# Two-layer gated-mixer trunk with a feed-forward block and top-2 expert mixture

A Trainium2 kernel in raw Bass, and a series of changes to it. Each change is traced through the code, then its result is given.

The kernel runs two mixer layers with a dense feed-forward block, then a mixture-of-experts block as a run-time loop over `n_items` items (8 to 13), each with up to 96 token slots of one expert. SP streams each item's weights as 84 halves through a ring of 21 slots in `mem`; `moe_in` tells PE that a half has landed and `half_used` tells SP that it may be overwritten. PE accumulates gate products in banks 0 and 1, up products in banks 2 and 3 (those of the last step in banks 0 and 1 too), and down products and scatters in banks 4 to 7. ACT and DVE turn these banks into activations and residual updates, and DVE also computes the row numbers by which Pool fetches the next item's tokens from `hn_rows`. Every engine runs its own stream, and only explicit semaphore waits order one against another.

## The inputs

The reference program's inputs, by name, type and shape:

~~~text
x: float32 [1, 256, 1024]
ln1_g: float32 [2, 1024]
w_in: float32 [2, 1024, 5136]
w_a2: float32 [2, 16, 256]
b_a: float32 [2, 256]
conv_w: float32 [2, 3, 512]
gla_norm_g: float32 [2, 128]
w_branch: float32 [2, 2, 512, 1024]
w_out: float32 [2, 1024, 1024]
ln2_g: float32 [2, 1024]
ffn_w_gate: float32 [1, 1024, 2816]
ffn_w_up: float32 [1, 1024, 2816]
ffn_w_down: float32 [1, 2816, 1024]
w_router: float32 [1, 1024, 8]
moe_w_gate: float32 [1, 8, 1024, 3584]
moe_w_up: float32 [1, 8, 1024, 3584]
moe_w_down: float32 [1, 8, 3584, 1024]
final_g: float32 [1024]
~~~

## The kernel

This version passes the check below. Parts that the changes do not touch are left out, as marked.

~~~python
from contextlib import ExitStack
import numpy as np
import concourse.bass as bass
from concourse import mybir
F32 = mybir.dt.float32
F32R = mybir.dt.float32r
I32 = mybir.dt.int32
F16 = mybir.dt.float16
ALU = mybir.AluOpType
ACT = mybir.ActivationFunctionType
AX = mybir.AxisListType
P = 128
D = 1024
SEQ = 256
TB = SEQ // P
KT = D // P
DEPTH = 2
CONV = 512
CB = CONV // P
TAPS = 3
HEADS = 4
DK = 64
DV = 128
KW = HEADS * DK
VW = HEADS * DV
HP = HEADS // 2
RANK = 16
TAU = 16.0
L = 64
NCH = SEQ // L
FF = 2816
NE = 8
TOPK = 2
FFE = 3584
EPS = 1e-6
LEVELS = [32, 16, 8, 4, 2, 1]
NL = len(LEVELS)
CHUNK = 2048
PIECE = CHUNK // 2
R = 6
H = 6
C_X, C_GB, C_GC = 0, CONV, 2 * CONV
C_Q = 3 * CONV
C_K = C_Q + KW
C_V = C_K + KW
C_GO = C_V + VW
C_AL = C_GO + VW
C_GA = C_AL + RANK
C_GBR = C_GA + D
WIN = ([("q", C_Q), ("k", C_K), ("v0", C_V), ("v1", C_V + 256), ("xc0", C_X), ("xc1", C_X + 256),
# ... lines 51 to 53 left out
MIX_CHUNKS = 1 + len(WIN) + 4 + 4
MIX_PIECES = 2 * MIX_CHUNKS
UNIT_NAMES = (["alow"] + [w[0] for w in WIN] + [f"ya{n}" for n in range(4)] + [f"yb{n}" for n in range(4)]
              + [f"wo{n}" for n in range(4)])
UNIT = {name: n for n, name in enumerate(UNIT_NAMES)}
UNIT_PIECES = {"alow": 2, **{w[0]: 4 + 2 * n for n, w in enumerate(WIN)}, "ya0": 44, "ya1": 44, "ya2": 46, "ya3": 46,
               "yb0": 48, "yb1": 48, "yb2": 50, "yb3": 50, "wo0": 56, "wo1": 56, "wo2": 58, "wo3": 58}
N_TURNED = 10
STEPS = FF // 256
FFN_PIECES = 6 * STEPS
WIDTH = [1024, 1024, 1024, 512]
OFF = [0, 1024, 2048, 3072]
ESTEPS = len(WIDTH)
LAST = ESTEPS - 1
PART = [w // P for w in WIDTH]
G_AT = [0, 16, 40, 64]
U_AT = [8, 24, 48]
D_AT = [32, 56, 72, 80]
HALF = CHUNK // 2
ITEM_HALVES = 84
RM = 21
W_HALVES = 9
MOE_AT = [R * CHUNK + HALF * p for p in range(W_HALVES)] + [CHUNK + HALF * p for p in range(10)] + [0, HALF]
def loaded(n):
    if G_AT[LAST] <= n < D_AT[LAST - 1]:
        return 2 * (n % 2 == 0)
    return 1
SLOTS = 96
GROUPS = SLOTS // 32
LV = (SEQ - 1) // SLOTS
EXTRA = (SEQ * TOPK) // (SLOTS + 1)
MAX_ITEMS = NE + EXTRA
QUARTERS = 4
QW = D // QUARTERS
MIX_BASE = [0, MIX_PIECES + FFN_PIECES]
FFN_BASE = MIX_PIECES
MOE_BASE = 2 * MIX_PIECES + FFN_PIECES
assert sum(WIDTH) == FFE and ITEM_HALVES % RM == 0 and MOE_BASE // 2 % R == MOE_AT[W_HALVES] // CHUNK
K_ID, K_PW = 0, 128
K_BASE = K_PW + HEADS
K_TRI, K_ONE, K_IOTA, K_RESET = (K_BASE + P * n for n in range(4))
K_LVL = K_RESET + SEQ
K_REV = K_LVL + (NL + 1) * L
K_EID = K_REV + NE
K_END = K_EID + NE
K_ROW = K_END
K_SLOT = K_ROW + SEQ
K_ALL = K_SLOT + GROUPS
def constants():
# ... lines 103 to 116 left out
    c[:, K_ROW:K_ROW + SEQ] = QUARTERS * np.arange(SEQ)[None, :] + a[:, None] // 32
    c[:, K_SLOT:K_SLOT + GROUPS] = 32 * np.arange(GROUPS)[None, :] + a[:, None] % 32 + 1
    return c
def trunk(nc, x_d, ln1_d, w_in_d, w_a2_d, small_d, gla_g_d, w_br_d, w_out_d, ln2_d, fg_d, fu_d, fd_d,
          w_r_d, eg_d, eu_d, ed_d, fin_d, const_d, out_d):
    with ExitStack() as ctx:
        def sb(name, shape, dt=F32):
            return ctx.enter_context(nc.sbuf_tensor(name, shape, dt))
        def sem(name):
            return ctx.enter_context(nc.semaphore(name))
        bank = [ctx.enter_context(nc.psum_tensor(f"bank{n}", [P, 512], F32)) for n in range(8)]
        WORK = 16904
        mem = sb("mem", [P, R * CHUNK + WORK])
        def raw(slot, first=0, size=CHUNK):
            if isinstance(slot, int):
                return mem[:, slot * CHUNK + first:slot * CHUNK + first + size]
            return mem[:, bass.ds(slot * CHUNK + first, size)]
        w_hi = sb("w_hi", [P, H, PIECE], F32R)
        w_lo = sb("w_lo", [P, H, PIECE], F32R)
        const = sb("const", [P, K_END])
        x = sb("x", [P, TB, D])
        gain = sb("gain", [P, D])
# ... lines 139 to 147 left out
        KEYS = MAX_ITEMS + 1
        LATE = W_HALVES * HALF + 3 * 768
        KEY_AT = LATE + SEQ // 2
        FETCH_AT = KEY_AT + KEYS * SEQ // 2
        hn_rows = nc.dram_tensor("hn_rows", (SEQ * QUARTERS, QW), F32, kind="Internal").ap()
        key_cols = nc.dram_tensor("key_cols", (KEYS, SEQ), F16, kind="Internal").ap()
# ... lines 154 to 157 left out
        def carve(at, *shape):
            n = int(np.prod(shape))
            flat = mem[:, R * CHUNK + at:R * CHUNK + at + n]
            if len(shape) == 1:
                return flat
            names = "abcd"[:len(shape)]
            spec = f"p ({' '.join(names)}) -> p {' '.join(names)}"
            return flat.rearrange(spec, **dict(zip(names, shape)))
# ... lines 166 to 172 left out
        u = carve(9216, CB, SEQ + 2)
        cv = carve(10248, CB, SEQ)
        kd = carve(9216, TB, HP, P)
        st = carve(9728, NCH - 1, HP, DV)
        sc = carve(10496, TB, HEADS, L)
        bb, zz, la = carve(11272, HP, SEQ), carve(11784, HP, SEQ), carve(12296, HP, SEQ)
        eb = la
        al = carve(10248, SEQ)
        KEPT = WORK - 4096
        assert KEPT >= max(R * CHUNK, 12808)
        hn = carve(KEPT, TB, D)
        gate = carve(KEPT, 2, KT, SEQ)
        sg = carve(KEPT + 2048, 512)
        hf = carve(KEPT + 2560, 2, 512)
        rt = carve(KEPT + 3584, 512)
        lt = hf[0:NE, 0, 0:SEQ]
        ex = carve(W_HALVES * HALF, GROUPS, KT, 32)
        eh = [carve(W_HALVES * HALF + 768 * n, 768) for n in (1, 2)]
        key_line = carve(LATE, SEQ // 2)[0:KEYS, :].bitcast(F16)
        key_rows = carve(KEY_AT, KEYS * SEQ // 2).bitcast(F16).rearrange("p (i t) -> p i t", i=KEYS)
        fetched = carve(FETCH_AT, GROUPS * QW)
        slot_const = carve(FETCH_AT + GROUPS * QW, SEQ + GROUPS)
        row_of, slot_of = slot_const[:, 0:SEQ], slot_const[:, SEQ:SEQ + GROUPS]
        assert FETCH_AT + GROUPS * QW + SEQ + GROUPS <= KEPT + 2048
        row_sum = rt[:, 0:GROUPS * SEQ // 2].bitcast(F16).rearrange("p (g t) -> p g t", g=GROUPS)
        row_f, row_i = rt[:, 384:384 + GROUPS], rt[:, 388:388 + GROUPS].bitcast(I32)
        assert GROUPS * SEQ // 2 <= 384
        msg = carve(KEPT + 2048, 768)
        mhf = carve(KEPT + 2816, 768)
        def mixed(n, h):
            return bank[n][:, :].rearrange("p (g h n) -> p g h n", g=2, h=2)[:, :, h, :]
        def moe_half(n, size=1):
            at = MOE_AT[n % RM]
            return mem[:, at:at + size * HALF]
        small = sb("small", [P, DEPTH, CB * TAPS + HP])
        wa2 = sb("wa2", [RANK, DEPTH, KW])
        glag = sb("glag", [P, DEPTH, DV])
        ss = sb("ss", [P, 2 * TB])
        ms = sb("ms", [P, TB])
        rs = sb("rs", [P, TB])
        oss = sb("oss", [P, TB, HEADS])
        ors = sb("ors", [P, TB, HEADS])
        keys = sb("keys", [P, TB, MAX_ITEMS + 1])
        gates = sb("gates", [P, TB, MAX_ITEMS + 1])
        items = sb("items", [P, 1 + MAX_ITEMS], I32)
        ident = const[:, K_ID:K_ID + P]
        ones = const[:, K_ONE:K_ONE + P]
        params_in = sem("params_in")
        base_in, mix_in = sem("base_in"), sem("mix_in")
# ... lines 222 to 224 left out
        moe_in = [sem(f"moe_in{n}") for n in range(RM)]
        half_used = sem("half_used")
        hi_done, lo_done, piece_used = sem("hi_done"), sem("lo_done"), sem("piece_used")
        turned = sem("turned")
# ... lines 229 to 252 left out
        perm_done, gather_full, ex_done, pt_done = (sem(n) for n in (
            "perm_done", "gather_full", "ex_done", "pt_done"))
        keys_turned, keys_copied = sem("keys_turned"), sem("keys_copied")
        hn_out, keys_out, keys_in, rows_sum, rows_done, fetch_in = (sem(n) for n in (
            "hn_out", "keys_out", "keys_in", "rows_sum", "rows_done", "fetch_in"))
        esg_done, ehf_done, eh_done = (sem(n) for n in ("esg_done", "ehf_done", "eh_done"))
        ey_h, ey_l, scat_full, scat_done = (sem(n) for n in (
            "ey_h", "ey_l", "scat_full", "scat_done"))
        stored = sem("stored")
        def turns(ap, parts=2):
            return ap.rearrange("p (b a) -> p a b", b=parts)
        def unturned(ap, blocks=1):
            return ap.rearrange("p (m a b) -> p m b a", m=blocks, b=2)
        def own(ap, t):
            return ap.rearrange("p (a b) -> p a b", b=TB)[:, :, t]
        def halves(ap):
            return ap.rearrange("p m (b a) -> p m b a", b=2)
        def later(ap, size):
            return ap.rearrange("p (n s m) -> p n s m", s=2, m=size)[:, :, 1, :]
# ... lines 272 to 282 left out
        NORM_TURNED = [N_TURNED * (n // 2) + 6 * (n % 2) for n in range(4)]
        block = ctx.enter_context(nc.Block())
        @block.sync
        def _(sp):
            def load(c, src, wait=None):
                if wait is not None:
                    sp.wait_ge(lo_done, wait)
                elif c >= R:
                    sp.wait_ge(lo_done, 2 * (c - R) + 2)
                dst = raw(c % R).rearrange("p (k n) -> p k n", k=src.shape[1])
                sp.dma_start(dst, src).then_inc(raw_in[c % R], 16)
            def rows(w, k0, nk, c0, ncol):
                return w[k0 * P:(k0 + nk) * P, c0:c0 + ncol].rearrange("(k p) n -> p k n", p=P)
            def load_gain(n, src):
                if n:
                    sp.wait_ge(hn_done, 4 * n)
                sp.dma_start(gain[:, :], src.partition_broadcast(P)).then_inc(gain_in, 16)
            for t in range(TB):
                sp.dma_start(x[:, t, :], x_d[0, t * P:(t + 1) * P, :]).then_inc(x_in[t], 16)
            sp.dma_start(const[:, 0:K_BASE], const_d[:, 0:K_BASE]).then_inc(base_in, 16)
            load_gain(0, ln1_d[0])
            load(0, rows(w_in_d[0], 0, KT, C_AL, 256))
# ... lines 305 to 307 left out
            load(2, rows(w_in_d[0], 0, KT, WIN[1][1], 256))
            sp.dma_start(const[:, K_BASE:K_END], const_d[:, K_BASE:K_END]).then_inc(params_in, 16)
            sp.dma_start(glag[:, :, :], gla_g_d.partition_broadcast(P)).then_inc(params_in, 16)
            sp.dma_start(wr_raw[:, :, :], w_r_d[0].rearrange("(k p) e -> p k e", p=P)).then_inc(params_in, 16)
# ... lines 312 to 347 left out
                def kn(w, k, nk, cols):
                    w = w[0].rearrange("e (k p) n -> e p k n", p=P)[bass.ds(e, 1), :, k:k + nk, cols]
                    return w.rearrange("m p k n -> (m p) k n")
                def put(n, src):
                    free(n)
                    sp.dma_start(moe_half(n).rearrange("p (k n) -> p k n", k=1), src).then_inc(moe_in[n % RM], 16)
# ... lines 354 to 370 left out
            def free_first(n):
                if n < W_HALVES:
                    sp.wait_ge(turned, N_TURNED + 6)
                elif n < RM:
                    sp.wait_ge(lo_done, 2 * (MOE_BASE // 2 - R + (n - W_HALVES) // 2) + 2)
                else:
                    sp.wait_ge(half_used, n - RM + 2)
            load_item(0, free_first)
            with sp.Fori(1, NE) as i:
                load_item(i, lambda n: sp.wait_ge(half_used, ITEM_HALVES * i + n - RM + 2))
            load_gain(4, fin_d)
            sp.wait_ge(routed, 1)
            n_items = sp.value_load(items[0:1, 0:1], min_val=NE, max_val=MAX_ITEMS)
            with sp.If(n_items > NE):
                with sp.Fori(NE, n_items) as i:
                    e = sp.value_load(items[0:1, bass.ds(i + 1, 1)], min_val=0, max_val=NE - 1)
                    load_item(e, lambda n: sp.wait_ge(half_used, ITEM_HALVES * i + n - RM + 2))
            for n in range(2 * TB):
                t, cols = n // 2, slice(512 * (n % 2), 512 * (n % 2) + 512)
# ... lines 390 to 393 left out
        def _(act):
            cur = [0]
            chain = [0]
            def step(ins):
                chain[0] += 1
                ins.then_inc(act_step, 1)
                act.wait_ge(act_step, chain[0])
# ... lines 401 to 410 left out
            def until(q):
                while cur[0] < min(q, MOE_BASE):
                    n = cur[0]
                    split(n)
                    cur[0] += 1
            def full(l, name):
                act.wait_ge(piece_used, MIX_BASE[l] + UNIT_PIECES[name])
                return bank[UNIT[name] % 4]
            def norm_squares(n, parts, done=0):
                for p in parts:
# ... lines 421 to 427 left out
                    nc.scalar.activation(hn[:, p // 2, cols], x[:, p // 2, cols], ACT.Square,
                                         accum_out=ss[:, p:p + 1]).then_inc(sq_done, 1)
            def norm_transposed(n, parts):
                for m in parts:
                    act.wait_ge(turned, NORM_TURNED[n] + m + 1)
                    nc.scalar.copy(xt_hi[:, 2 * m:2 * m + 2, :],
                                   bank[4 * (n % 2) + m][:, :].rearrange("p (k t) -> p k t", k=2)).then_inc(th_done, 1)
            for l in range(DEPTH):
                base = MIX_BASE[l]
                def after(chunk, base=base):
                    until(base + 2 * chunk + 2 + H)
# ... lines 439 to 510 left out
                if l == 0:
# ... lines 512 to 520 left out
                    with act.Fori(0, (STEPS - 1) // 2) as r:
                        for s in range(2):
                            first = q0 + 4 + 6 * s
                            def loop_split(lo, hi, first=first):
                                for n in range(lo, hi):
                                    q = first + H + n
                                    split(q, turn=16 * r + 16 * (q // 2 // R + 1), used=12 * r + q - H + 1)
                            loop_split(0, 2)
                            act.wait_ge(piece_used, 12 * r + first + 2)
                            nc.scalar.activation(sg[:, :], bank[0][:, :], ACT.Silu).then_inc(sg_done, 1)
                            loop_split(2, 4)
# ... lines 532 to 537 left out
            act.wait_ge(dif_done, 1)
            nc.scalar.activation(rt[:, 64:66], rt[:, 66:68], ACT.Exp).then_inc(pex_done, 1)
            def output_split(used):
                act.wait_ge(half_used, used)
                nc.scalar.copy(ys_hi[:, 0:512], bank[4][:, :]).then_inc(ey_h, 1)
                nc.scalar.copy(ys_hi[:, 512:768], bank[5][:, 0:256]).then_inc(ey_h, 1)
            act.wait_ge(routed, 1)
            n_items = act.value_load(items[0:1, 0:1], min_val=NE, max_val=MAX_ITEMS)
            with act.Fori(0, n_items) as i:
                def gate_silu(s):
                    act.wait_ge(half_used, ITEM_HALVES * i + G_AT[s] + 8 + 1)
                    if s:
                        act.wait_ge(ehf_done, 2 * ESTEPS * i + 2 * s)
# ... lines 551 to 564 left out
        def _(dve):
            cur = [0]
            chain = [0]
            def step(ins):
                chain[0] += 1
                ins.then_inc(dve_step, 1)
                dve.wait_ge(dve_step, chain[0])
            def split(q, done=None):
                dve.wait_ge(hi_done, q + 1 if done is None else done)
                src = raw(q // 2 % R, q % 2 * PIECE, PIECE)
                nc.vector.tensor_tensor(w_lo[:, q % H, :], src, w_hi[:, q % H, :].bitcast(F32),
                                        ALU.subtract).then_inc(lo_done, 1)
            def until(q):
                while cur[0] < min(q, MOE_BASE):
                    n = cur[0]
                    split(n)
                    cur[0] += 1
            def full(l, name):
                dve.wait_ge(piece_used, MIX_BASE[l] + UNIT_PIECES[name])
                return bank[UNIT[name] % 4]
            def norm(n, add, between=None):
                def first_square(t):
                    dve.wait_ge(sq_done, 4 * n + 2 * t + 1)
                    nc.vector.tensor_scalar(ms[:, t:t + 1], ss[:, 2 * t:2 * t + 1], 1.0 / D, EPS, ALU.mult, ALU.add
                                            ).then_inc(sq_half, 1)
                def mean_square(t):
                    dve.wait_ge(sq_half, 2 * n + t + 1)
                    dve.wait_ge(sq_done, 4 * n + 2 * t + 2)
                    nc.vector.scalar_tensor_tensor(out=ms[:, t:t + 1], in0=ss[:, 2 * t + 1:2 * t + 2], scalar=1.0 / D,
                                                   in1=ms[:, t:t + 1], op0=ALU.mult, op1=ALU.add).then_inc(ms_done, 1)
# ... lines 595 to 602 left out
                            def quarter(ap, q=q):
                                return ap.rearrange("p (j q r) -> p j q r", q=QUARTERS, r=32)[:, :, q, :]
# ... lines 605 to 626 left out
            def norm_transposed(n, parts):
                for m in parts:
                    dve.wait_ge(th_done, 4 * n + m + 1)
                    nc.vector.tensor_tensor(xt_lo[:, 2 * m:2 * m + 2, :],
                                            bank[4 * (n % 2) + m][:, :].rearrange("p (k t) -> p k t", k=2),
                                            xt_hi[:, 2 * m:2 * m + 2, :].bitcast(F32), ALU.subtract
                                            ).then_inc(tl_done, 1)
            def residual_add(p, src, n):
                t, cols = p // 2, slice(512 * (p % 2), 512 * (p % 2) + 512)
                own_x = x[:, t, cols].rearrange("p (b a) -> p b a", b=2)
                nc.vector.tensor_tensor(own_x, own_x, unturned(src[:, :])[:, 0, :, :], ALU.add).then_inc(x_new, 1)
# ... lines 638 to 645 left out
                def after(chunk, base=base):
                    until(base + 2 * chunk + 2 + H)
# ... lines 648 to 650 left out
                    def add_ffn(p):
                        if p < 3:
                            dve.wait_ge(y_full, 1 + (1, 1, 2)[p])
                        else:
                            dve.wait_ge(piece_used, FFN_BASE + FFN_PIECES)
                        residual_add(p, bank[4 + p], 2)
# ... lines 657 to 806 left out
                def add_mixer(p, l=l):
                    t, half = p // 2, p % 2
                    if t == 0:
                        dve.wait_ge(y_full, 3 * l + 1)
                    else:
                        dve.wait_ge(piece_used, MIX_BASE[l] + MIX_PIECES - 2 + 2 * half)
                    residual_add(p, bank[UNIT[f"wo{2 * half + t}"] % 4], 2 * l + 1)
# ... lines 814 to 819 left out
                    def hidden(count, s, used):
                        dve.wait_ge(sg_done, count)
                        dve.wait_ge(piece_used, used)
                        nc.vector.tensor_tensor(hf[:, s, :], sg[:, :], bank[1][:, :], ALU.mult).then_inc(hf_done, 1)
                        dve.wait_ge(fh_h, count)
                        nc.vector.tensor_tensor(fh_lo[:, s, :, :], hf[:, s, :].rearrange("p (k t) -> p k t", k=2),
                                                fh_hi[:, s, :, :].bitcast(F32), ALU.subtract).then_inc(fh_l, 1)
# ... lines 827 to 842 left out
            def r2(at):
                return rt[:, at:at + TB]
            def r8(at):
                return rt[:, at:at + TB * NE].rearrange("p (b e) -> p b e", b=TB)
# ... lines 847 to 849 left out
            sel = rt[:, 136:136 + EXTRA * LV * NE].rearrange("p (n e) -> p n e", n=EXTRA)
            fitems = rt[:, 216:216 + 1 + MAX_ITEMS]
            deep = rt[:, 232:232 + EXTRA]
            prod = rt[:, 240:240 + 3 * EXTRA * LV * NE].rearrange("p (m n e) -> p m n e", m=3, n=EXTRA)
            rev = const[:, K_REV:K_REV + NE]
            dve.wait_ge(lg_full, 1)
            nc.vector.tensor_copy(lt.rearrange("p (b a) -> p b a", b=2), unturned(bank[0][0:NE, 0:SEQ])[:, 0, :, :]
# ... lines 857 to 859 left out
            def pick(logits, best, one):
                step(nc.vector.tensor_reduce(best, logits, AX.X, ALU.max))
                for t in range(TB):
                    ins = nc.vector.scalar_tensor_tensor(out=tmp[:, t, :], in0=logits[:, t, :], scalar=best[:, t:t + 1],
                                                         in1=rev, op0=ALU.is_equal, op1=ALU.mult)
                step(ins)
                step(nc.vector.tensor_reduce(k1, tmp, AX.X, ALU.max))
                for t in range(TB):
                    ins = nc.vector.tensor_scalar(one[:, t, :], rev, k1[:, t:t + 1], None, ALU.is_equal)
                step(ins)
            pick(lg, m1, one1)
# ... lines 871 to 880 left out
            for t in range(TB):
                ins = nc.vector.tensor_scalar(perm[:, t, :], const[:, K_IOTA:K_IOTA + SLOTS], keys[:, t, 0:1], None,
                                              ALU.is_equal)
            ins.then_inc(perm_done, 1)
            for v in range(LV):
                ins = nc.vector.tensor_scalar(over[:, v * NE:(v + 1) * NE], cnt, float(SLOTS * (v + 1)), None, ALU.is_gt)
            step(ins)
            step(nc.vector.tensor_tensor_scan(run, const[:, K_ONE:K_ONE + LV * NE], over, 0.0, ALU.mult, ALU.add))
            nc.vector.tensor_copy(fitems[:, 1:1 + NE], const[:, K_EID:K_EID + NE])
            nc.vector.tensor_scalar(fitems[:, 0:1], run[:, LV * NE - 1:LV * NE], float(NE), None, ALU.add)
            for n in range(EXTRA):
                ins = nc.vector.scalar_tensor_tensor(out=sel[:, n, :], in0=run, scalar=float(n + 1), in1=over,
                                                     op0=ALU.is_equal, op1=ALU.mult)
            step(ins)
            step(nc.vector.tensor_reduce(deep, sel[:, :, NE:LV * NE], AX.X, ALU.add))
# ... lines 896 to 904 left out
            picked([(keys[:, t, 0:NE], keys[:, t, NE:NE + EXTRA]) for t in range(TB)]
                   + [(const[:, K_EID:K_EID + NE], fitems[:, 1 + NE:1 + NE + EXTRA])])
            for t in range(TB):
                ins = nc.vector.scalar_tensor_tensor(out=keys[:, t, NE:NE + EXTRA], in0=deep, scalar=-float(SLOTS),
                                                     in1=keys[:, t, NE:NE + EXTRA], op0=ALU.mult, op1=ALU.add)
            step(ins)
            step(nc.vector.tensor_scalar(keys[:, :, NE:NE + EXTRA], keys[:, :, NE:NE + EXTRA], -float(SLOTS), None, ALU.add))
            nc.vector.tensor_copy(items[:, :], fitems).then_inc(routed, 1)
            ex_flat = ex.rearrange("p g k s -> p (g k s)")
            def slot_rows(i):
                def keys_of(j):
                    return key_rows[:, bass.ds(j, 1), :].rearrange("p m t -> p (m t)")
                dve.wait_ge(keys_in, 32)
                for g in range(GROUPS):
                    ins = nc.vector.tensor_scalar(perm_t[:, g * SEQ:(g + 1) * SEQ], keys_of(i), slot_of[:, g:g + 1], None,
                                                  ALU.is_equal)
                ins.then_inc(pt_done, 1)
                for g in range(GROUPS):
                    nc.vector.scalar_tensor_tensor(out=row_sum[:, g, :], in0=keys_of(i + 1), scalar=slot_of[:, g:g + 1],
                                                   in1=row_of, op0=ALU.is_equal, op1=ALU.mult,
                                                   accum_out=row_f[:, g:g + 1]).then_inc(rows_sum, 1)
                dve.wait_ge(rows_sum, GROUPS * i + GROUPS)
                nc.vector.tensor_copy(row_i, row_f).then_inc(rows_done, 1)
            def fetched_turn(i):
                dve.wait_ge(fetch_in, 16 * GROUPS * i)
                nc.vector.transpose(ex_flat, fetched).then_inc(ex_done, 1)
            def output_split(count):
                dve.wait_ge(ey_h, count + 1)
                nc.vector.tensor_tensor(ys_lo[:, 0:512], bank[4][:, :], ys_hi[:, 0:512].bitcast(F32), ALU.subtract)
                dve.wait_ge(ey_h, count + 2)
                nc.vector.tensor_tensor(ys_lo[:, 512:768], bank[5][:, 0:256], ys_hi[:, 512:768].bitcast(F32), ALU.subtract
                                        ).then_inc(ey_l, 1)
            def residual(n, count, i):
                t, half = n // 2, n % 2
                dve.wait_ge(scat_full, count + 1)
                for q in (2 * half, 2 * half + 1):
                    cols = slice(256 * q, 256 * q + 256)
                    ins = nc.vector.scalar_tensor_tensor(out=x[:, t, cols], in0=bank[4 + q][:, 256 * t:256 * t + 256], scalar=gates[:, t, i],
                                                         in1=x[:, t, cols], op0=ALU.mult, op1=ALU.add)
                ins.then_inc(scat_done, 1)
# ... lines 945 to 960 left out
            dve.wait_ge(keys_turned, 1)
            nc.vector.tensor_copy(key_line, bank[3][0:KEYS, SEQ:2 * SEQ]).then_inc(keys_copied, 1)
            dve.wait_ge(routed, 1)
            n_items = dve.value_load(items[0:1, 0:1], min_val=NE, max_val=MAX_ITEMS)
            with dve.Fori(0, n_items) as i:
                def hidden(s):
                    used, silu = (U_AT[s] if s < LAST else G_AT[s]) + 8, 2 * ESTEPS * i + 2 * s
                    dve.wait_ge(half_used, ITEM_HALVES * i + used + 1)
                    two, one = WIDTH[s] // 2, WIDTH[s] // 4
                    dve.wait_ge(esg_done, silu + 1)
# ... lines 971 to 997 left out
            norm(4, lambda p: residual(p, n_items, bass.ds(n_items, 1)))
        @block.gpsimd
        def _(pool):
            chain = [0]
            def step(ins):
                chain[0] += 1
                ins.then_inc(pool_step, 1)
                pool.wait_ge(pool_step, chain[0])
            def root(n):
                for t in range(TB):
                    pool.wait_ge(ms_done, 2 * n + t + 1)
                    nc.gpsimd.tensor_tensor(rs[:, t:t + 1], ms[:, t:t + 1], const[:, K_PW:K_PW + 1], ALU.pow
                                            ).then_inc(rs_done, 1)
            pool.wait_ge(base_in, 16)
            for l in range(DEPTH):
                root(2 * l)
                for h in range(HP):
                    pool.wait_ge(b_done, l + 1)
                    b_h = bb[:, h, :]
                    for n, m in enumerate(LEVELS):
                        blk = b_h.rearrange("p (a s m) -> p a s m", s=2, m=m)
                        dst = exd[:, n, :].rearrange("p (a s m) -> p a s m", s=2, m=m)
                        mid = blk[:, :, 0, m - 1:m].to_broadcast([P, SEQ // (2 * m), m])
                        nc.gpsimd.tensor_tensor(dst[:, :, 0, :], mid, blk[:, :, 0, :], ALU.subtract)
                        nc.gpsimd.tensor_tensor(dst[:, :, 1, :], blk[:, :, 1, :], mid, ALU.subtract)
                    blk = b_h.rearrange("p (c m) -> p c m", m=L)
                    nc.gpsimd.tensor_tensor(exd[:, NL, :].rearrange("p (c m) -> p c m", m=L),
                                            blk[:, :, L - 1:L].to_broadcast([P, NCH, L]), blk, ALU.subtract
                                            ).then_inc(expo_done, 1)
                    pool.wait_ge(exp_done, HP * l + h + 1)
                    if h == 0:
                        pool.wait_ge(q_done, l + 1)
                        pool.wait_ge(k_done, l + 1)
                        if l:
                            pool.wait_ge(o_full, TB * l)
                    nc.gpsimd.tensor_tensor(kdT[:, h, :], kT[:, h, :], exd[:, NL, :], ALU.mult).then_inc(kd_made, 1)
                    if h == 0:
                        pool.wait_ge(eb_done, l + 1)
                        nc.gpsimd.tensor_tensor(qiT[:, :, :], qT[:, :, :], eb[:, :, :], ALU.mult).then_inc(qi_done, 1)
                    if h:
                        pool.wait_ge(sc_full, 4 * l + 2)
                    for n in range(NL):
                        nc.gpsimd.tensor_tensor(later(qe[:, n, :], LEVELS[n]), later(qT[:, h, :], LEVELS[n]),
                                                later(exd[:, n, :], LEVELS[n]), ALU.mult)
                        ins = nc.gpsimd.tensor_tensor(ke[:, n, :], kT[:, h, :], exd[:, n, :], ALU.mult)
                    ins.then_inc(qk_done, 1)
                    pool.wait_ge(qk_done, HP * l + h + 1)
                pool.wait_ge(silu_done, 2 * l + 2)
                if l == 0:
                    pool.wait_ge(params_in, 48)
                for t in range(TB):
                    g4 = gs[:, t, :].rearrange("p (h n) -> p h n", h=HEADS)
                    ins = nc.gpsimd.tensor_tensor(g4, g4, glag[:, l, :].unsqueeze(1).to_broadcast([P, HEADS, DV]), ALU.mult)
                ins.then_inc(gs_done, 1)
                for t in range(TB):
                    pool.wait_ge(oms_done, TB * l + t + 1)
                    nc.gpsimd.tensor_tensor(ors[:, t, :], oss[:, t, :], const[:, K_PW:K_PW + HEADS], ALU.pow
                                            ).then_inc(ors_done, 1)
                root(2 * l + 1)
            pool.wait_ge(hn_done, 4 * 4)
            nc.gpsimd.dma_start(hn_rows.rearrange("(t p q) n -> p t (q n)", p=P, q=QUARTERS), hn[:, :, :]
                                ).then_inc(hn_out, 16)
            pool.wait_ge(routed, 1)
            n_items = pool.value_load(items[0:1, 0:1], min_val=NE, max_val=MAX_ITEMS)
            pool.wait_ge(hn_out, 16)
            pool.wait_ge(keys_copied, 1)
            nc.gpsimd.dma_start(key_cols[:, :], key_line).then_inc(keys_out, 16)
            pool.wait_ge(keys_out, 16)
            nc.gpsimd.dma_start(key_rows.rearrange("p i t -> p (i t)"),
                                key_cols.rearrange("i t -> (i t)").partition_broadcast(P)).then_inc(keys_in, 16)
            nc.gpsimd.dma_start(slot_const, const_d[:, K_ROW:K_ALL]).then_inc(keys_in, 16)
            with pool.Fori(1, n_items) as i:
                pool.wait_ge(hn_out, 16)
                pool.wait_ge(rows_done, i)
                for g in range(GROUPS):
                    nc.gpsimd.indirect_dma_start(fetched[:, g * QW:(g + 1) * QW], None, hn_rows[:, :],
                                                 bass.IndirectOffsetOnAxis(ap=row_i[:, g:g + 1], axis=0)
                                                 ).then_inc(fetch_in, 16)
            root(2 * DEPTH)
        @block.tensor
        def _(pe):
            def mm(out, lhs, rhs, first=False, last=False):
                return nc.tensor.matmul(out, lhs, rhs, start=first, stop=last, skip_group_check=True)
            def mm3(out, sta, mov, first=False, last=False):
                mm(out, sta[0], mov[0], first)
                mm(out, sta[0], mov[1])
                return mm(out, sta[1], mov[0], False, last)
            def piece(q, done=None):
                pe.wait_ge(lo_done, q + 1 if done is None else done)
                return w_hi[:, q % H, :], w_lo[:, q % H, :]
            def pair(p, f):
                return f(p[0]), f(p[1])
            def claim(l, name):
                n = UNIT[name]
                if n >= 4:
                    pe.wait_ge(*unit_read(l, UNIT_NAMES[n - 4]))
                else:
                    pe.wait_ge(tl_done, 8 * l + n + 1)
                return bank[n % 4]
# ... lines 1097 to 1131 left out
            def keep_warm(count):
                for _ in range(count):
                    mm(bank[7][:, :], zeros[:, :], zeros[:, 0:1].to_broadcast([P, 512]), True, True)
# ... lines 1135 to 1137 left out
            for l in range(DEPTH):
# ... lines 1139 to 1142 left out
                def win(n, base=base, l=l):
                    name = WIN[n][0]
                    out = claim(l, name)
                    f = tokens if name[:2] in ("v0", "v1", "go") else channels
                    f(out, base + 2 + 2 * n)
# ... lines 1148 to 1222 left out
                for a in range(2):
# ... lines 1224 to 1234 left out
                    if a == 0:
                        ins.then_inc(o_part, 1)
                def branch(q0, y, first, names, l=l):
                    outs = [claim(l, name) for name in names]
                    for half in range(2):
                        w = pair(piece(q0 + half), lambda a: a.rearrange("p (k n) -> p k n", k=2))
                        for k in range(2):
                            kk = 2 * half + k
                            if first is not None and k == 0:
                                pe.wait_ge(yt_l, first + half + 1)
                            for b in range(4):
                                ins = mm3(outs[b // 2][:, b % 2 * SEQ:(b % 2 + 1) * SEQ],
# ... lines 1247 to 1303 left out
                    def down_part(w, s, k, t, half, last=False):
                        return mm3(bank[4 + 2 * t + half][:, :],
                                   (own(fh_hi[:, s, k, :], t), own(fh_lo[:, s, k, :], t)),
                                   pair(w, lambda a: turns(a[:, 512 * half:512 * half + 512])), False, last)
# ... lines 1308 to 1349 left out
            pe.wait_ge(mask_done, 1)
            masks = rt[:, 80:96].rearrange("p (b e) -> p b e", b=TB)
            tri = const[:, K_TRI:K_TRI + P]
            nc.tensor.matmul(bank[5][:, 0:NE], tri, masks[:, 0, :], start=True, stop=True)
            nc.tensor.matmul(bank[5][:, NE:2 * NE], tri, masks[:, 1, :], start=True, stop=False)
# ... lines 1355 to 1358 left out
            def strided(w, q):
                return w.rearrange("p (j q r) -> p j q r", q=4, r=32)[:, :, q, :]
            def gather():
                for g in range(GROUPS):
                    cols = slice(g % 2 * 256, (g % 2 + 1) * 256)
                    for t in range(TB):
                        for q in range(4):
                            ins = mm(bank[g // 2][32 * q:32 * q + 32, cols],
                                     perm[:, t, 32 * g:32 * g + 32].bitcast(F32), hn[:, t, q * QW:(q + 1) * QW],
                                     t == 0 and g % 2 == 0, t == TB - 1)
                    if g:
                        ins.then_inc(gather_full, 1)
            def scatter(ys_count):
                pe.wait_ge(ey_l, ys_count)
                pe.wait_ge(pt_done, ys_count - 1)
                for t in range(TB):
                    for ys in (ys_hi, ys_lo):
                        for g in range(GROUPS):
                            at = (g * TB + t) * P
                            for q in range(4):
                                rows = slice(32 * q, 32 * q + 32)
                                ins = mm(bank[4 + q][:, 256 * t:256 * t + 256], perm_t[rows, at:at + P],
                                         ys[rows, 256 * g:256 * g + 256],
                                         t == 0 and ys is ys_hi and g == 0, ys is ys_lo and g == GROUPS - 1)
                ins.then_inc(scat_full, 1)
            pe.wait_ge(rank_full, 1)
            pe.wait_ge(rank_read, 1)
            for n in range(4, 8):
                ins = mm(bank[n][:, :], zeros[:, :], zeros[:, 0:1].to_broadcast([P, 512]), True, True)
                if n == 5:
                    ins.then_inc(half_used, 1)
            ins.then_inc(scat_full, 1)
            pe.wait_ge(perm_done, 1)
            gather()
            def half(i, n):
                loads = [m for m in range(ITEM_HALVES) if m % RM == n % RM for _ in range(loaded(m))]
                if loaded(n):
                    count = sum(m <= n for m in loads)
                    pe.wait_ge(moe_in[n % RM], 16 * len(loads) * i + 16 * count)
                return moe_half(n)
            def wide_unit(i, banks, at, ks):
                for kk in ks:
                    w = half(i, at + kk)
                    for g in range(GROUPS):
                        cols = slice(g % 2 * 256, (g % 2 + 1) * 256)
                        for q in range(4):
                            ins = mm(banks[g // 2][32 * q:32 * q + 32, cols], ex[:, g, kk, :],
                                     strided(w, q), kk == 0 and g % 2 == 0, kk == KT - 1)
                    ins.then_inc(half_used, 1)
            def expert_down(i, s, blocks):
                for n in blocks:
                    w = half(i, D_AT[s] + n)
                    first, last = s == 0 and n == 0, s == LAST and n == PART[s] - 1
                    for g in range(GROUPS):
                        at = 32 * (g * PART[s] + n)
                        cols = slice(g % 2 * 256, (g % 2 + 1) * 256)
                        for q in range(4):
                            ins = mm(bank[4 + g // 2][32 * q:32 * q + 32, cols], eh[s % 2][:, at:at + 32],
                                     w[:, q * 256:(q + 1) * 256], first and g % 2 == 0, last)
                    ins.then_inc(half_used, 1)
            gate_banks, up_banks = (bank[0], bank[1]), (bank[2], bank[3])
            def item(i, lead, first=False):
                pe.wait_ge(ex_done, i + 1)
                if not first:
                    pe.wait_ge(ehf_done, 2 * ESTEPS * i)
                wide_unit(i, gate_banks, G_AT[0], range(4))
                if first:
                    pe.wait_ge(routed, 1)
                    for t in range(TB):
                        ins = nc.tensor.transpose(bank[3][0:KEYS, SEQ + t * P:SEQ + (t + 1) * P], keys[:, t, :], ident)
                    ins.then_inc(keys_turned, 1)
                wide_unit(i, gate_banks, G_AT[0], range(4, 8))
                if first:
                    pe.wait_ge(keys_copied, 1)
                wide_unit(i, up_banks, U_AT[0], range(4))
                if lead:
                    scatter(i + 1)
                wide_unit(i, up_banks, U_AT[0], range(4, 8))
                pe.wait_ge(scat_done, 4 * i + 4)
                for s in range(1, LAST):
                    pe.wait_ge(esg_done, 2 * ESTEPS * i + 2 * s)
                    wide_unit(i, gate_banks, G_AT[s], range(8))
                    pe.wait_ge(ehf_done, 2 * ESTEPS * i + 2 * s)
                    wide_unit(i, up_banks, U_AT[s], range(8))
                    pe.wait_ge(eh_done, ESTEPS * i + s)
                    expert_down(i, s - 1, range(8))
                pe.wait_ge(esg_done, 2 * ESTEPS * i + 2 * LAST)
                wide_unit(i, gate_banks, G_AT[LAST], range(8))
                pe.wait_ge(eh_done, ESTEPS * i + LAST)
                expert_down(i, LAST - 1, range(8))
                pe.wait_ge(eh_done, ESTEPS * i + ESTEPS)
                expert_down(i, LAST, range(4))
# ... lines 1451 to 1459 left out
def kernel(**inputs):
# ... lines 1461 to 1468 left out
    feed = [("x", a["x"]), ("ln1", a["ln1_g"]), ("w_in", a["w_in"]), ("w_a2", a["w_a2"]),
            ("small", np.ascontiguousarray(np.concatenate([taps, bias], axis=2))), ("gla_g", a["gla_norm_g"]),
            ("w_br", a["w_branch"]), ("w_out", a["w_out"]), ("ln2", a["ln2_g"]), ("fg", a["ffn_w_gate"]),
            ("fu", a["ffn_w_up"]), ("fd", a["ffn_w_down"]), ("w_r", w_router), ("eg", a["moe_w_gate"]),
            ("eu", a["moe_w_up"]), ("ed", a["moe_w_down"]), ("fin", a["final_g"]), ("const", constants())]
    arrays = {f"in_{name}_dram": value for name, value in feed}
    args = [nc.dram_tensor(name, value.shape, F32, kind="ExternalInput").ap() for name, value in arrays.items()]
    args.append(nc.dram_tensor("out_0_dram", (1, SEQ, D), F32, kind="ExternalOutput").ap())
# ... lines 1477 to 1480 left out
~~~

## The check

Each version is built for the chip and then run in the instruction-level simulator with its race detector on. The run must end, and the outputs must be finite and agree with the reference within bounds. A version can fail by a data race (a PSUM bank conflict among them), a semaphore race, a deadlock, NaN or inf, wrong values, a read of memory that it has not written, or a refusal by the build. The simulator fills memory that was never written with NaN and refuses most reads of bytes that still belong to an earlier tile.

## Change 1, to the kernel above

~~~diff
--- before.py
+++ after.py
@@ -194,9 +194,8 @@
         slot_const = carve(FETCH_AT + GROUPS * QW, SEQ + GROUPS)
         row_of, slot_of = slot_const[:, 0:SEQ], slot_const[:, SEQ:SEQ + GROUPS]
         assert FETCH_AT + GROUPS * QW + SEQ + GROUPS <= KEPT + 2048
-        row_sum = rt[:, 0:GROUPS * SEQ // 2].bitcast(F16).rearrange("p (g t) -> p g t", g=GROUPS)
-        row_f, row_i = rt[:, 384:384 + GROUPS], rt[:, 388:388 + GROUPS].bitcast(I32)
-        assert GROUPS * SEQ // 2 <= 384
+        row_sum, row_f = rt[:, 0:SEQ], rt[:, SEQ:SEQ + GROUPS]
+        row_i = rt[:, SEQ + GROUPS:SEQ + 2 * GROUPS].bitcast(I32)
         msg = carve(KEPT + 2048, 768)
         mhf = carve(KEPT + 2816, 768)
         def mixed(n, h):
@@ -920,10 +919,10 @@
                                                   ALU.is_equal)
                 ins.then_inc(pt_done, 1)
                 for g in range(GROUPS):
-                    nc.vector.scalar_tensor_tensor(out=row_sum[:, g, :], in0=keys_of(i + 1), scalar=slot_of[:, g:g + 1],
-                                                   in1=row_of, op0=ALU.is_equal, op1=ALU.mult,
-                                                   accum_out=row_f[:, g:g + 1]).then_inc(rows_sum, 1)
-                dve.wait_ge(rows_sum, GROUPS * i + GROUPS)
+                    ins = nc.vector.scalar_tensor_tensor(out=row_sum, in0=keys_of(i + 1), scalar=slot_of[:, g:g + 1],
+                                                         in1=row_of, op0=ALU.is_equal, op1=ALU.mult,
+                                                         accum_out=row_f[:, g:g + 1])
+                    step(ins)
                 nc.vector.tensor_copy(row_i, row_f).then_inc(rows_done, 1)
             def fetched_turn(i):
                 dve.wait_ge(fetch_in, 16 * GROUPS * i)
@@ -1067,7 +1066,6 @@
                                 key_cols.rearrange("i t -> (i t)").partition_broadcast(P)).then_inc(keys_in, 16)
             nc.gpsimd.dma_start(slot_const, const_d[:, K_ROW:K_ALL]).then_inc(keys_in, 16)
             with pool.Fori(1, n_items) as i:
-                pool.wait_ge(hn_out, 16)
                 pool.wait_ge(rows_done, i)
                 for g in range(GROUPS):
                     nc.gpsimd.indirect_dma_start(fetched[:, g * QW:(g + 1) * QW], None, hn_rows[:, :],
@@ -1385,9 +1383,7 @@
             pe.wait_ge(rank_read, 1)
             for n in range(4, 8):
                 ins = mm(bank[n][:, :], zeros[:, :], zeros[:, 0:1].to_broadcast([P, 512]), True, True)
-                if n == 5:
-                    ins.then_inc(half_used, 1)
-            ins.then_inc(scat_full, 1)
+            ins.then_inc(half_used, 1)
             pe.wait_ge(perm_done, 1)
             gather()
             def half(i, n):
@@ -1421,15 +1417,12 @@
                 pe.wait_ge(ex_done, i + 1)
                 if not first:
                     pe.wait_ge(ehf_done, 2 * ESTEPS * i)
-                wide_unit(i, gate_banks, G_AT[0], range(4))
+                wide_unit(i, gate_banks, G_AT[0], range(8))
                 if first:
                     pe.wait_ge(routed, 1)
                     for t in range(TB):
                         ins = nc.tensor.transpose(bank[3][0:KEYS, SEQ + t * P:SEQ + (t + 1) * P], keys[:, t, :], ident)
                     ins.then_inc(keys_turned, 1)
-                wide_unit(i, gate_banks, G_AT[0], range(4, 8))
-                if first:
-                    pe.wait_ge(keys_copied, 1)
                 wide_unit(i, up_banks, U_AT[0], range(4))
                 if lead:
                     scatter(i + 1)
~~~

The change reuses one fp32 `row_sum` under `step`, drops the in-loop `hn_out` wait, moves one `half_used` increment, removes a `scat_full` increment, and transposes `keys` after all eight gate blocks without `keys_copied`. Two things are to be checked: whether `scat_full` still reaches each count that `residual` awaits, and whether `step` orders `row_sum` and `row_f` accesses in every pass of `slot_rows`.

`residual` waits `dve.wait_ge(scat_full, count + 1)`. The zero matmuls no longer raise `scat_full`, so even the wait for 1 must now be met by a `scatter`. In `slot_rows`, `step` waits for a count fixed at tracing; a repeated pass finds `dve_step` already there, so the shared `row_sum` goes unordered, a second fault. Neither is met first: `slot_rows` waits `keys_in`, which Pool raises only after `keys_copied`, and DVE's item loop and the closing `norm(4, ...)` stand behind the `key_line` copy.

That copy reads `bank[3][0:KEYS, SEQ:2 * SEQ]`, partitions 0 to 13, after `keys_turned`. PE raises `keys_turned` on the second transpose and goes straight on to `wide_unit(i, up_banks, U_AT[0], range(4))`. With `kk` = 0, groups 0 and 1 put eight matmuls in bank 2; the ninth, group 2, writes `bank[3][0:32, 0:256]`.

No line makes PE wait for `keys_copied`. The Trainium skill's PSUM page says that two engines in one bank and quadrant collide even on disjoint columns, so this write races the copy.

Verdict: it fails with a data race.

Result: the version failed with a data race.

~~~text
PsumBankConflict: PSUM bank conflict (core 0): DVE READ(bank3) and the earlier PE WRITE(bank3) both use PSUM bank 3, partitions 0-31, and nothing orders them: the earlier instruction is PE instruction #4458 and engine DVE is only synchronized with PE instructions through #4449. Two engines may not access one 2048-byte PSUM bank within the same 32-partition quadrant at the same time, reads included and whether or not their bytes overlap (here partitions 0-31 on PE and 0-13 on DVE): the bank is one single-ported RAM per partition and the hardware does not arbitrate. On trn2 the NEFF runs to completion and NRT reports TRAINIUM_NC_ERROR_TYPE_PSUM_COLLISION (NRT_EXEC_COMPLETED_WITH_ERR, code 1004), a colliding read can return corrupted data and a colliding Activation or DVE write is mostly dropped; measured for every pairing of a PE write, an Activation read or write and a DVE read or write in one block, clean across quadrants and across banks. Order the two with a semaphore wait, or put them on different banks. (neuron-cc's scheduler fences such pairs, in a pass concourse does not run; Tile serializes the accesses to each PSUM bank.)
[cut]
~~~

## Change 2, to the kernel above

~~~diff
--- before.py
+++ after.py
@@ -1067,7 +1067,6 @@
                                 key_cols.rearrange("i t -> (i t)").partition_broadcast(P)).then_inc(keys_in, 16)
             nc.gpsimd.dma_start(slot_const, const_d[:, K_ROW:K_ALL]).then_inc(keys_in, 16)
             with pool.Fori(1, n_items) as i:
-                pool.wait_ge(hn_out, 16)
                 pool.wait_ge(rows_done, i)
                 for g in range(GROUPS):
                     nc.gpsimd.indirect_dma_start(fetched[:, g * QW:(g + 1) * QW], None, hn_rows[:, :],
~~~

The change removes the wait on `hn_out` from the Pool loop that issues the indirect DMAs, leaving the wait on `rows_done` there. Two things are to be checked: whether the `hn_out` wait ahead of the loop orders the store to `hn_rows` before every `indirect_dma_start`, and whether `rows_done` at `i` guarantees that `row_i` is written and `fetched` is free to overwrite.

`hn_rows` is written by one DMA from `hn`, which raises `hn_out` by 16, its full completion increment. Pool executes `pool.wait_ge(hn_out, 16)` ahead of `pool.wait_ge(keys_copied, 1)`, and so ahead of the loop. No other printed line raises `hn_out`, none lowers it and none writes `hn_rows`, so the count stays at 16. Every `indirect_dma_start` is issued later in Pool's own stream, so each one reads rows that have landed.

`row_i` is written by `nc.vector.tensor_copy(row_i, row_f).then_inc(rows_done, 1)`, once per `slot_rows`. Pass `i` waits for count `i`, so pass 1 needs the first copy and pass `n_items - 1` needs that many. `fetched` is read by DVE, in `fetched_turn(i)`, after 48 counts of `fetch_in` for each pass.

The deleted wait counted only the store of `hn`; it could never hold Pool back for DVE's copy or transpose. The line that ties Pool to DVE, `pool.wait_ge(rows_done, i)`, still stands directly ahead of the three DMAs, so both buffers keep their order.

Verdict: it passes the check.

Result: the version passed the check.

## Change 3, on top of change 2

~~~diff
--- before.py
+++ after.py
@@ -188,15 +188,15 @@
         lt = hf[0:NE, 0, 0:SEQ]
         ex = carve(W_HALVES * HALF, GROUPS, KT, 32)
         eh = [carve(W_HALVES * HALF + 768 * n, 768) for n in (1, 2)]
+        pool_mark = rt[:, 508:509]
         key_line = carve(LATE, SEQ // 2)[0:KEYS, :].bitcast(F16)
         key_rows = carve(KEY_AT, KEYS * SEQ // 2).bitcast(F16).rearrange("p (i t) -> p i t", i=KEYS)
         fetched = carve(FETCH_AT, GROUPS * QW)
         slot_const = carve(FETCH_AT + GROUPS * QW, SEQ + GROUPS)
         row_of, slot_of = slot_const[:, 0:SEQ], slot_const[:, SEQ:SEQ + GROUPS]
         assert FETCH_AT + GROUPS * QW + SEQ + GROUPS <= KEPT + 2048
-        row_sum = rt[:, 0:GROUPS * SEQ // 2].bitcast(F16).rearrange("p (g t) -> p g t", g=GROUPS)
-        row_f, row_i = rt[:, 384:384 + GROUPS], rt[:, 388:388 + GROUPS].bitcast(I32)
-        assert GROUPS * SEQ // 2 <= 384
+        row_sum, row_f = rt[:, 0:SEQ], rt[:, SEQ:SEQ + GROUPS]
+        row_i = rt[:, SEQ + GROUPS:SEQ + 2 * GROUPS].bitcast(I32)
         msg = carve(KEPT + 2048, 768)
         mhf = carve(KEPT + 2816, 768)
         def mixed(n, h):
@@ -920,10 +920,10 @@
                                                   ALU.is_equal)
                 ins.then_inc(pt_done, 1)
                 for g in range(GROUPS):
-                    nc.vector.scalar_tensor_tensor(out=row_sum[:, g, :], in0=keys_of(i + 1), scalar=slot_of[:, g:g + 1],
-                                                   in1=row_of, op0=ALU.is_equal, op1=ALU.mult,
-                                                   accum_out=row_f[:, g:g + 1]).then_inc(rows_sum, 1)
-                dve.wait_ge(rows_sum, GROUPS * i + GROUPS)
+                    ins = nc.vector.scalar_tensor_tensor(out=row_sum, in0=keys_of(i + 1), scalar=slot_of[:, g:g + 1],
+                                                         in1=row_of, op0=ALU.is_equal, op1=ALU.mult,
+                                                         accum_out=row_f[:, g:g + 1])
+                    step(ins)
                 nc.vector.tensor_copy(row_i, row_f).then_inc(rows_done, 1)
             def fetched_turn(i):
                 dve.wait_ge(fetch_in, 16 * GROUPS * i)
@@ -1068,6 +1068,7 @@
             nc.gpsimd.dma_start(slot_const, const_d[:, K_ROW:K_ALL]).then_inc(keys_in, 16)
             with pool.Fori(1, n_items) as i:
                 pool.wait_ge(rows_done, i)
+                nc.gpsimd.tensor_tensor(pool_mark, const[:, K_PW:K_PW + 1], const[:, K_PW:K_PW + 1], ALU.mult)
                 for g in range(GROUPS):
                     nc.gpsimd.indirect_dma_start(fetched[:, g * QW:(g + 1) * QW], None, hn_rows[:, :],
                                                  bass.IndirectOffsetOnAxis(ap=row_i[:, g:g + 1], axis=0)
~~~

The change shares one fp32 `row_sum` among the groups, replaces the `rows_sum` semaphore with `step`, moves `row_f` and `row_i`, and adds a Pool write to `pool_mark` in each loop pass. Two things are to be checked: whether `step` orders the `row_sum` and `row_f` accesses in every execution of `slot_rows`, and whether the `pool_mark` writes conflict with no other access to `rt`.

`step` advances the Python list `chain` at tracing, so the three calls in `slot_rows` wait for fixed counts, c+1 to c+3. Pool's waits on `rows_done` run to `n_items - 1`, a run-time number of at least 7, and one `slot_rows` raises it by 1, so the traced body runs repeatedly.

The first execution leaves `dve_step` at c+3 or more. In the second, each wait returns at once, and group 1 writes `row_sum`, `rt[:, 0:SEQ]`, unordered against group 0's write of the same columns. No printed line reads `row_sum`, so that overlap alone harms no chip. The copy into `row_i` reads `row_f` behind the same spent wait, though, and the Trainium skill's VectorE page reports such reads as stale.

`pool_mark` is column 508, clear of these views, whose last column is 261. Its write has no `then_inc`, so successive passes are unordered, a second fault. Pool's second write waits for `rows_done` at 2, raised at the end of the second `slot_rows`, so the `row_sum` race comes first.

Verdict: it fails with a data race.

Result: the version failed with a data race.

~~~text
RaceCondition: Single-core race (core 0)
WRITE(mem) without proper synchronization with prior op WRITE(mem) which is DVE instruction #609, but this WRITE is only synchronized with DVE instructions through #605.
Prior Instruction I-3240 : DVE TensorScalarPtr out=[dt.float32@mem_set+28680:[[29192, 128], [1, 256]], dt.float32@mem_set+28936:[[29192, 128], [1, 1]]] in=[dt.float16@mem_set:R[DVE_tmp_3247][[58384, 128], [1, 256]], dt.float32@mem_set+26752:[[29192, 128], [1, 1]], dt.float32@mem_set+26496:[[29192, 128], [1, 256]]] op0=AluOpType.is_equal reverse0=False op1=AluOpType.mult reverse1=False apply_transpose=False is_tensor_scalar_addr=False is_scalar_tensor_tensor=True is_tensor_tensor_scan=False negate_second_output=False  update:S[dve_step]++1
[cut]
~~~
